# A change to a kernel

A Trainium2 kernel in Tile for eight cores. Each change is traced through the code before it is run; then its result is given, and at the end why.

## The reference

~~~python
import math
import jax, jax.numpy as jnp
from jax import lax
import numpy as np
D_MODEL = 2048
BATCH = 1
SEQ = 256
DEPTH = 1
N_MEM = 256
CONV_WIDTH = D_MODEL // 2
CONV_K = 3
HG_HEADS = 8
HG_KEY_DIM = 128
HG_VAL_DIM = D_MODEL // 2 // HG_HEADS
HG_FWIDTH = HG_HEADS * HG_KEY_DIM
HG_VWIDTH = HG_HEADS * HG_VAL_DIM
HG_CHUNK = 64
LOG_TINY = 1e-30
MEM_HEADS = 4
MEM_HEAD_DIM = D_MODEL // 2 // MEM_HEADS
MEM_WIDTH = MEM_HEADS * MEM_HEAD_DIM
BRANCH_WIDTH = D_MODEL // 2
N_BRANCH = 3
FFN_DIM = 256 * (-(-8 * D_MODEL // (3 * 256)))
RMS_EPS = 1e-6
IN_SPLITS = [CONV_WIDTH, CONV_WIDTH, CONV_WIDTH,
             HG_FWIDTH, HG_FWIDTH, HG_VWIDTH, HG_VWIDTH,
             MEM_WIDTH,
             D_MODEL, D_MODEL, D_MODEL]
N_IN = sum(IN_SPLITS)
kernel_name = 'hybrid_conv_hgrn2_memxattn_block'
def rms_norm(x, w):
    xf = x.astype(jnp.float32)
    y = xf * lax.rsqrt(jnp.mean(xf * xf, axis=-1, keepdims=True) + RMS_EPS)
    return (y * w.astype(jnp.float32)).astype(x.dtype)
def causal_dwconv3(u, w):
    s = u.shape[1]
    up = jnp.pad(u, ((0, 0), (CONV_K - 1, 0), (0, 0)))
    return up[:, :s] * w[0] + up[:, 1:s + 1] * w[1] + up[:, 2:] * w[2]
def hgrn2_chunked(q, k, v, log_f):
    bsz, s, h, dk = q.shape
    dv = v.shape[-1]
    n = s // HG_CHUNK
    def chunks(a):
        a = a.astype(jnp.float32).reshape(bsz, n, HG_CHUNK, h, a.shape[-1])
        return jnp.moveaxis(a, 1, 0)
    qc, kc, vc = chunks(q), chunks(k), chunks(v)
    bc = jnp.cumsum(chunks(log_f), axis=2)
    mask = jnp.tril(jnp.ones((HG_CHUNK, HG_CHUNK), dtype=bool))[None, :, :, None, None]
    def step(state, inp):
        qi, ki, vi, bi = inp
        o_inter = jnp.einsum('bchk,bhkv->bchv', qi * jnp.exp(bi), state)
        diff = bi[:, :, None] - bi[:, None, :]
        decay = jnp.where(mask, jnp.exp(jnp.minimum(diff, 0.0)), 0.0)
        scores = jnp.einsum('bihk,bijhk,bjhk->bhij', qi, decay, ki)
        o_intra = jnp.einsum('bhij,bjhv->bihv', scores, vi)
        b_last = bi[:, -1]
        k_to_end = ki * jnp.exp(b_last[:, None] - bi)
        state = jnp.exp(b_last)[..., None] * state + jnp.einsum('bjhk,bjhv->bhkv', k_to_end, vi)
        return state, o_inter + o_intra
    s0 = jnp.zeros((bsz, h, dk, dv), jnp.float32)
    _, o = lax.scan(step, s0, (qc, kc, vc, bc))
    return jnp.moveaxis(o, 0, 1).reshape(bsz, s, h, dv)
def setup_float32(seed: int = 0) -> dict:
    key = jax.random.key(0)
    ks = jax.random.split(key, 20)
    def nrm(k, shape, scale):
        return jax.random.normal(k, shape, jnp.float32) * scale
    def gain(k):
        return 1.0 + nrm(k, (DEPTH, D_MODEL), 0.02)
    return {
        'x': nrm(ks[0], (BATCH, SEQ, D_MODEL), 1.0),
        'mem': nrm(ks[1], (BATCH, N_MEM, D_MODEL), 1.0),
        'w_in': nrm(ks[2], (DEPTH, D_MODEL, N_IN), D_MODEL ** -0.5),
        'conv_mix_w': nrm(ks[3], (DEPTH, CONV_K, CONV_WIDTH), CONV_K ** -0.5),
        'hg_lower_bounds': nrm(ks[4], (DEPTH, HG_FWIDTH), 0.1),
        'hg_norm_w': 1.0 + nrm(ks[5], (DEPTH, HG_VWIDTH), 0.02),
        'w_mem_kv': nrm(ks[6], (DEPTH, D_MODEL, 2 * MEM_WIDTH), D_MODEL ** -0.5),
        'w_branch': nrm(ks[7], (DEPTH, N_BRANCH, BRANCH_WIDTH, D_MODEL), BRANCH_WIDTH ** -0.5),
        'w_out': nrm(ks[8], (DEPTH, D_MODEL, D_MODEL), D_MODEL ** -0.5),
        'norm_mix_pre': gain(ks[9]),
        'norm_mix_post': gain(ks[10]),
        'norm_mem': gain(ks[11]),
        'norm_ffn_pre': gain(ks[12]),
        'norm_ffn_post': gain(ks[13]),
        'w_ffn_up': nrm(ks[14], (DEPTH, D_MODEL, 2 * FFN_DIM), D_MODEL ** -0.5),
        'conv_ffn_w': nrm(ks[15], (DEPTH, CONV_K, FFN_DIM), CONV_K ** -0.5),
        'conv_ffn_b': nrm(ks[16], (DEPTH, FFN_DIM), 0.01),
        'w_ffn_down': nrm(ks[17], (DEPTH, FFN_DIM, D_MODEL), FFN_DIM ** -0.5),
    }
def reference_float32(x, mem, w_in, conv_mix_w, hg_lower_bounds, hg_norm_w, w_mem_kv, w_branch, w_out,
              norm_mix_pre, norm_mix_post, norm_mem, norm_ffn_pre, norm_ffn_post,
              w_ffn_up, conv_ffn_w, conv_ffn_b, w_ffn_down):
    bsz, s, _ = x.shape
    dt = x.dtype
    lb_soft = jax.nn.softmax(hg_lower_bounds.astype(jnp.float32), axis=0)
    lb_all = jnp.cumsum(lb_soft, axis=0) - lb_soft[0]
    split_idx = list(np.cumsum(IN_SPLITS)[:-1])
    for l in range(DEPTH):
        h = rms_norm(x, norm_mix_pre[l])
        proj = jnp.einsum('bsd,dn->bsn', h, w_in[l])
        (cb, cc, cv, hq, hf, hi, hg, mq, ga, gb, gm) = jnp.split(proj, split_idx, axis=-1)
        y_a = cb * causal_dwconv3(cc * cv, conv_mix_w[l])
        q = jax.nn.silu(hq).reshape(bsz, s, HG_HEADS, HG_KEY_DIM) * (HG_KEY_DIM ** -0.5)
        lb = jnp.clip(lb_all[l], 0.0, 1.0).reshape(HG_HEADS, HG_KEY_DIM)
        zf = hf.astype(jnp.float32).reshape(bsz, s, HG_HEADS, HG_KEY_DIM)
        log_f = jnp.logaddexp(jnp.log(lb + LOG_TINY), jnp.log1p(-lb) + jax.nn.log_sigmoid(zf))
        k = -jnp.expm1(log_f)
        vin = hi.reshape(bsz, s, HG_HEADS, HG_VAL_DIM)
        o = hgrn2_chunked(q, k, vin, log_f)
        o = o * lax.rsqrt(jnp.mean(o * o, axis=-1, keepdims=True) + RMS_EPS)
        o = o * hg_norm_w[l].astype(jnp.float32).reshape(HG_HEADS, HG_VAL_DIM)
        y_b = (o.reshape(bsz, s, HG_VWIDTH) * jax.nn.silu(hg.astype(jnp.float32))).astype(dt)
        mh = rms_norm(mem, norm_mem[l])
        mk, mv = jnp.split(jnp.einsum('bmd,dn->bmn', mh, w_mem_kv[l]), 2, axis=-1)
        qh = mq.reshape(bsz, s, MEM_HEADS, MEM_HEAD_DIM)
        kh = mk.reshape(bsz, N_MEM, MEM_HEADS, MEM_HEAD_DIM)
        vh = mv.reshape(bsz, N_MEM, MEM_HEADS, MEM_HEAD_DIM)
        sc = jnp.einsum('bshd,bmhd->bhsm', qh, kh).astype(jnp.float32) * (MEM_HEAD_DIM ** -0.5)
        p = jax.nn.softmax(sc, axis=-1).astype(dt)
        y_m = jnp.einsum('bhsm,bmhd->bshd', p, vh).reshape(bsz, s, MEM_WIDTH)
        merged = (jax.nn.sigmoid(ga) * jnp.einsum('bsc,cd->bsd', y_a, w_branch[l, 0])
                  + jax.nn.sigmoid(gb) * jnp.einsum('bsc,cd->bsd', y_b, w_branch[l, 1])
                  + jax.nn.sigmoid(gm) * jnp.einsum('bsc,cd->bsd', y_m, w_branch[l, 2]))
        mix_out = jnp.einsum('bsd,de->bse', merged, w_out[l])
        x = x + rms_norm(mix_out, norm_mix_post[l])
        h2 = rms_norm(x, norm_ffn_pre[l])
        up_g, up_v = jnp.split(jnp.einsum('bsd,df->bsf', h2, w_ffn_up[l]), 2, axis=-1)
        act = jax.nn.gelu(causal_dwconv3(up_g, conv_ffn_w[l]) + conv_ffn_b[l], approximate=True) * up_v
        ffn_out = jnp.einsum('bsf,fd->bsd', act, w_ffn_down[l])
        x = x + rms_norm(ffn_out, norm_ffn_post[l])
    return x
_drawn_inputs = setup_float32
def setup_float32(seed=0):
    import zlib
    import numpy as np
    out = dict(_drawn_inputs(seed))
    spreads = {}
    factors = {'hg_norm_w': 27.154,
     'norm_mix_post': 3.478,
     'norm_mem': 8.0,
     'norm_ffn_pre': 3.504,
     'norm_ffn_post': 16.631,
     'conv_ffn_b': 24.296}
    for name, (base, spread) in spreads.items():
        noise = np.random.default_rng([zlib.crc32(name.encode()), seed]).standard_normal(out[name].shape)
        drawn = base * np.exp(spread * noise) if base else spread * noise
        out[name] = __import__('jax').numpy.asarray(drawn.astype(out[name].dtype))
    for name, factor in factors.items():
        out[name] = (out[name] * factor).astype(out[name].dtype)
    return out
def setup_inputs():
    return {k: jnp.asarray(v).astype(jnp.bfloat16) for k, v in setup_float32(0).items()}
def reference(**inputs):
    out = reference_float32(**{k: v.astype(jnp.float32) for k, v in inputs.items()})
    return jax.tree.map(lambda v: v.astype(jnp.bfloat16), out)
~~~

## The kernel

This version passes the check below. Parts that the changes do not touch are left out, as marked.

~~~python
import numpy as np
import concourse.bass as bass
from concourse import mybir
from concourse.libnrt import CoreAddress, get_dma_mask_from_physical
F32 = mybir.dt.float32
BF = mybir.dt.bfloat16
I8 = mybir.dt.int8
ACTF = mybir.ActivationFunctionType
ALU = mybir.AluOpType
AX = mybir.AxisListType
ALL = ("core_a", "core_b", "hbm")
GROUPS = [list(range(8))]
EPS = 1e-6
TINY = 1e-30
LN2 = 0.6931471805599453
def input_shard_spec():
    return {
        "mem": (None, ALL, None),
        "conv_mix_w": (None, None, ALL),
        "hg_lower_bounds": (None, ALL),
        "hg_norm_w": (None, ALL),
        "w_branch": (None, None, None, ALL),
        "w_out": (None, ALL, None),
        "conv_ffn_w": (None, None, ALL),
        "conv_ffn_b": (None, ALL),
        "w_ffn_down": (None, ALL, None),
    }
def kernel(tc, ins, outs):
    nc = tc.nc
    V, S, PE, GP, SP = nc.vector, nc.scalar, nc.tensor, nc.gpsimd, nc.sync
# ... lines 31 to 41 left out
    with contextlib.ExitStack() as st:
# ... lines 43 to 50 left out
        def ps(shape, dt=F32):
            if ring[0] is not None:
                ring[0] = 1 - ring[0]
            return pp.tile(shape, dt, name="ps", tag="pd" if ring[0] else "ps")
        def big(shape, dt, nm):
            return tp.tile(shape, dt, name=nm, tag="rr", bufs=3)
        warm = cp.tile([128, 512], BF, name="warm")
        V.memset(warm[:], 0.0)
        def keep_warm(n, w=512):
            p = ps([128, 512])
            for _ in range(n):
                PE.matmul(p[:, 0:w], lhsT=warm[:, 0:128], rhs=warm[:, 0:w], start=True, stop=True)
        keep_warm(5)
        idones = cp.tile([128, 256], BF, name="idones")
        ident, ones = idones[:, 0:128], idones[:, 128:256]
        def select(ap, pattern, base, mult, op=ALU.is_ge):
            GP.affine_select(out=ap, in_=ap, pattern=pattern, compare_op=op, fill=0.0, base=base, channel_multiplier=mult)
# ... lines 68 to 70 left out
        stgA = cp.tile([16, 128], BF, name="stgA")
        S.dma_start(out=stgA[:], in_=ins["norm_mix_pre"][0].rearrange("(k p) -> k p", p=128))
        xin = xp.tile([128, 2, 2048], BF, name="xin", tag="x8")
        for t in range(2):
            S.dma_start(out=xin[:, t, 1024:2048], in_=ins["x"][0, 128 * t:128 * t + 128, 1024:2048])
        stf = cp.tile([4, 704], BF, name="stf")
# ... lines 77 to 79 left out
        blk = cp.tile([128, 2, 128], F32, name="blk")
        masks = cp.tile([128, 7, 128], I8, name="masks")
        stg = cp.tile([64, 128], BF, name="stg")
        fo = tp.tile([128, 2, 256], F32, name="fo", tag="fo")
        sc = tp.tile([128, 2, 128], BF, name="sc")
        u = tp.tile([128, 258], F32, name="u")
# ... lines 86 to 108 left out
        def cvec(val, nm):
            t = cp.tile([128, 1], F32, name=nm)
            V.memset(t[:], val)
            return t
        epst, two50, ln50, mhalf = cvec(EPS, "epst"), cvec(2.0 ** -50, "two50"), cvec(-50.0 * LN2, "ln50"), cvec(-0.5, "mhalf")
        zero = cvec(0.0, "zero")
        onesf = cp.tile([128, 128], F32, name="onesf")
        V.memset(onesf[:], 1.0)
        bulk = []
        ready = {}
        def load(dst, src, after=None, depth=2, last=True):
            i = SP.dma_start(out=dst, in_=src)
            if after is not None:
                tc.add_manual_dep(i.ins, after.ins.name,
                                  mybir.DependencyInfo(mybir.DependencyClass.Sync, mybir.DependencyReason.DATA),
                                  reason="behind an exchange")
            if len(bulk) >= 7:
                tc.add_manual_dep(i.ins, bulk[-depth].ins.name,
                                  mybir.DependencyInfo(mybir.DependencyClass.Sync, mybir.DependencyReason.DATA),
                                  reason="few bulk loads in flight")
            if last:
                bulk.append(i)
        def chunk(name):
            return wp.tile([128, 16, 256], BF, name=name, tag="w")
        def cols(name, src, off, depth=2):
            t = chunk(name)
            r = src[:, bass.ds(off, 256)].rearrange("(k p) n -> p k n", p=128)
            for h in range(2):
                load(t[:, 8 * h:8 * h + 8, :], r[:, 8 * h:8 * h + 8, :], None, depth)
            return t
        memo = tp.tile([128, 512], BF, name="memo", tag="m1")
        def load_x(t, h):
            load(xin[:, t, 1024 * h:1024 * h + 1024], ins["x"][0, 128 * t:128 * t + 128, 1024 * h:1024 * h + 1024])
# ... lines 142 to 148 left out
        rF = cp.tile([128, 256], F32, name="rF")
        rI = cp.tile([128, 256], F32, name="rI")
        rQ, rG, rV, rCB, rCC, rCV = [cp.tile([128, 256], BF, name="r" + n) for n in ("Q", "G", "V", "CB", "CC", "CV")]
        kT = cp.tile([128, 2, 256], BF, name="kT")
        kR = tp.tile([128, 2, 256], BF, name="kR", tag="m3")
        vA, vB = [tp.tile([128, 256], BF, name=n, tag=g) for n, g in (("vA", "ym"), ("vB", "yb"))]
        qT = cp.tile([128, 2, 256], BF, name="qT")
        yr = [cp.tile([128, 8, 256], BF, name="yr%d" % b) for b in range(3)]
        mixr = [cp.tile([128, 8, 256], BF, name="mixr%d" % t) for t in range(2)]
        h2r = [cp.tile([128, 2, 8, 8, 16], BF, name="h2r%d" % t) for t in range(2)]
        mT = xp.tile([128, 8, 8, 32], BF, name="mT", tag="x8")
# ... lines 160 to 162 left out
        def pair_send(slot, sends, arrive, count=32):
            sem = cc.sems[slot]
            for arm in tc.SwitchCoreId([mybir.EngineType.Pool], n=128):
                phys = arm.pa.phys
                for dst, src, j in sends(phys % 2):
                    to = CoreAddress.from_physical(phys - phys % 2 + j)
                    cc.remote_dma(dst, src, remote_sem=sem, pid=to.pnc, routing_id=to.rid,
                                  dma_engine_mask=get_dma_mask_from_physical(phys, phys - phys % 2 + j))
            cc.wait_inc(sem, count, acquire=[t for t in arrive])
        def halves(e, even, odd):
            return lambda par: [((odd if par else even)[:], e[:, j, :], j) for j in range(2)]
        junk = big([128, 2048], BF, "junk")
        def trans(h, t):
            pts = [ps([128, n, 128], BF) for n in (5, 3)]
            for k in range(8):
                kk = 8 * h + k
                PE.transpose(pts[k // 5][:, k % 5, :], xin[:, t, 128 * kk:128 * (kk + 1)], ident)
            V.tensor_tensor(hT[:, 8 * h:8 * h + 5, 128 * t:128 * (t + 1)], pts[0][:],
                            gx[:, 8 * h:8 * h + 5].unsqueeze(2).to_broadcast([128, 5, 128]), ALU.mult)
            for k in range(3):
                kk = 8 * h + 5 + k
                S.activation(hT[:, kk, 128 * t:128 * (t + 1)], pts[1][:, k, :], ACTF.Copy, scale=gx[:, kk:kk + 1])
        def squares(h, t, on_act):
            v = xin[:, t, 1024 * h:1024 * h + 1024]
            if on_act:
                S.activation(junk[:, 0:1024], v, ACTF.Square, accum_out=ssh[:, h, t:t + 1])
            else:
                V.scalar_tensor_tensor(junkv[:, 0:1024], v, 1.0, v, ALU.mult, ALU.mult, accum_out=ssh[:, h, t:t + 1])
        pstA = ps([128, 16], BF)
        PE.transpose(pstA[:], stgA[:], ident[0:16, 0:16])
        gx = cp.tile([128, 16], F32, name="gx")
        V.tensor_copy(gx[:], pstA[:])
        hT = tp.tile([128, 16, 256], BF, name="hT", tag="hT")
        ssx = cp.tile([128, 2], F32, name="ssx")
        ssh = cp.tile([128, 2, 2], F32, name="ssh")
        junkv = big([128, 2048], BF, "junkv")
        ssm = cp.tile([128, 1], F32, name="ssm")
        rm = cp.tile([128, 1], F32, name="rm")
        FT = [(384, 64), (448, 128), (576, 128), (0, 128), (128, 128), (256, 128)]
        def proj2(w, rhs, between={}):
            p = [ps([128, 256]) for _ in range(2)]
            for h in range(2):
                for c in range(2):
                    for k in range(8 * h, 8 * h + 8):
                        PE.matmul(p[c][:], lhsT=w[:, k, 128 * c:128 * c + 128], rhs=rhs(k), start=(k == 0), stop=(k == 15))
                    if 2 * h + c in between:
                        between[2 * h + c]()
            return p
        def xk(k):
            return hT[:, k, :]
        par = cp.tile([128, 64], F32, name="par")
        gm = par[:, 16:32]
        rt = cp.tile([128, 2], F32, name="rt")
        dg = tp.tile([128, 2, 128], F32, name="dg")
        mnb = tp.tile([128, 512], BF, name="mnb", tag="m2")
        def stats():
            pst = ps([128, 64], BF)
            PE.transpose(pst[:], stg[:], ident[0:64, 0:64])
            S.activation(rt[:], ssx[:], ACTF.Ln, bias=epst[:], scale=1.0 / 2048)
            S.activation(rt[:], rt[:], ACTF.Exp, scale=-0.5)
            for t in range(2):
                V.tensor_scalar(dg[:, t, :], ident, rt[:, t:t + 1], None, ALU.mult)
            V.tensor_copy(par[:], pst[:])
        def mem_stats():
            prm = ps([128, 1])
            PE.matmul(prm[:], lhsT=blk[:, 0, :], rhs=ssm[:], start=True, stop=True)
            S.activation(rm[:], prm[:], ACTF.Ln, bias=epst[:])
            S.activation(rm[:], rm[:], ACTF.Exp, scale=-0.5)
        def mem_part():
# ... lines 232 to 236 left out
            for k in range(4):
                V.tensor_tensor(ms.rearrange("p (q k) t -> p k t q", q=4)[:, k, :, :],
                                pmt[:].rearrange("p k (t q) -> p k t q", q=4)[:, k, :, :],
                                gm.rearrange("p (q k) -> p k q", q=4)[:, k, :].unsqueeze(1).to_broadcast([128, 32, 4]),
                                ALU.mult)
            ready["ms"] = GP.tensor_copy(ms8[:, 2:8, :].rearrange("p (h j) f -> p h (j f)", j=2),
                                        ms8[:, 0:2, :].rearrange("p j f -> p (j f)").unsqueeze(1).to_broadcast([128, 3, 512]))
            n_ = cc.remote_dma_broadcast_einops(
# ... lines 245 to 258 left out
        def scaled(p, dt, middle=None):
            e = big([128, 2, 256], dt, "e") if dt == F32 else t2.tile([128, 2, 256], dt, name="e")
            for c in range(2):
                ready["e"] = V.tensor_tensor(e[:, c, :], p[c][:], Rx[:], ALU.mult)
                if c == 0 and middle is not None:
                    middle()
            return e
        lb = cp.tile([128, 8], F32, name="lb")
# ... lines 267 to 275 left out
        Rx = cp.tile([128, 256], F32, name="Rx")
        def spread():
            pr = ps([128, 256])
            PE.matmul(pr[:], lhsT=onesf[:], rhs=dg[:].rearrange("p a b -> p (a b)"), start=True, stop=True)
            S.copy(Rx[:], pr[:])
            e1 = scaled(p1, F32)
            S.activation(junk[:, 0:512], memo[:], ACTF.Square, accum_out=ssm[:])
            pair_send(0, halves(e1, rF, rI), [rF[:], rI[:]])
        p2 = proj2(wP2, xk, {0: spread, 2: mem_stats})
        e2 = scaled(p2, BF, lambda: V.tensor_scalar(mnb[:], memo[:], rm[:], None, ALU.mult))
        pair_send(1, halves(e2, rQ, rG), [rQ[:], rG[:]])
        ready2 = ready["e"]
        def t1(nm, shape=(128, 256), dt=F32):
            return tp.tile(list(shape), dt, name=nm, tag=nm)
        def silu_a(z):
            zc = t2.tile([128, 256], F32, name="zc", tag="f1", bufs=4)
            V.tensor_scalar(zc[:], z, -40.0, None, ALU.max)
            S.activation(zc[:], zc[:], ACTF.Exp, scale=-1.0)
            S.activation(zc[:], zc[:], ACTF.Ln, bias=1.0)
            S.activation(zc[:], zc[:], ACTF.Exp, scale=-1.0)
            return zc
# ... lines 297 to 302 left out
        wP3 = chunk("wP3")
        for h, dep in enumerate((ready2, ready["ms"])):
            load(wP3[:, 8 * h:8 * h + 8, :],
                 w_mkv[bass.ds(parity * 1024, 1024), bass.ds(hd * 256 + 1024 * h, 256)].rearrange("(k p) n -> p k n", p=128), dep)
# ... lines 307 to 328 left out
        X = tp.tile([128, 7, 256], F32, name="X", tag="X")
        G = tp.tile([128, 7, 256], BF, name="G", tag="G")
        def decay(l, w, eng=None):
            eng = eng or V
            nb = 128 // w
            bv = bt[:].rearrange("p (n h w) -> p n h w", h=2, w=w)
            xv = X[:, l, :].rearrange("p (n h w) -> p n h w", h=2, w=w)
            ref = bv[:, :, 0, w - 1:w].to_broadcast([128, nb, w])
            eng.tensor_tensor(xv[:, :, 0, :], ref, bv[:, :, 0, :], ALU.subtract)
            eng.tensor_tensor(xv[:, :, 1, :], bv[:, :, 1, :], ref, ALU.subtract)
        def pair_gram(l, w):
            def vw(t):
                return t.rearrange("p (n h w) -> p n h w", h=2, w=w)
            xv, gv = vw(X[:, l, :]), vw(G[:, l, :])
            V.tensor_tensor(gv[:, :, 0, :], xv[:, :, 0, :], vw(kt[:])[:, :, 0, :], ALU.mult)
            V.tensor_tensor(gv[:, :, 1, :], xv[:, :, 1, :], vw(qt[:])[:, :, 1, :], ALU.mult)
        zq = silu_a(rQ[:])
        LW = (64, 32, 16, 8, 4, 2)
        nref = cp.tile([128, 2], F32, name="nref")
# ... lines 348 to 375 left out
        e4 = scaled(p4, BF)
        pair_send(3, lambda p: [(rCB[:], e4[:, j, :], j) if p else
                                (qT[:].rearrange("p a b -> p (a b)"), e4[:].rearrange("p a b -> p (a b)"), j)
                                for j in range(2)], [qT[:], rCB[:]])
# ... lines 380 to 392 left out
        def tok_major(src, dst):
            p = ps([128, 2, 128], BF)
            for t in range(2):
                PE.transpose(p[:, t, :], src[:, 128 * t:128 * t + 128], ident)
            S.copy(dst[:], p[:])
# ... lines 398 to 414 left out
        def mem_proj(h):
            p = ps([128, 2, 256])
            for c in range(2):
                for k in range(8):
                    PE.matmul(p[:, c, :], lhsT=wP3[:, 8 * h + k, 128 * c:128 * c + 128], rhs=mT[:, :, k, :],
                              start=(k == 0), stop=(k == 7))
            e = t2.tile([128, 2, 256], BF, name="e")
            S.copy(e[:], p[:])
            return p, e
        pk, ek = mem_proj(0)
        pair_send(2, lambda p: [(kR[:].rearrange("p a b -> p (a b)"), ek[:].rearrange("p a b -> p (a b)"), 1 - p)], [kR[:]], 16)
        tok_major(rIb, vt)
        grams()
        pv, ev = mem_proj(1)
        pair_send(13, lambda p: [((vB if p else vA)[:], ev[:, j, :], j) for j in range(2)], [vA[:], vB[:]])
        def keep_scores(l):
            V.copy_predicated(sc[:], masks[:, l, :].unsqueeze(1).to_broadcast([128, 2, 128]), pgs[l // 2][:, l % 2, :, :])
        gt = [cp.tile([128, 3, 2, 128], BF, name="gt%d" % t) for t in range(2)]
        def gate(zg, b, c, tok):
            sl = slice(128 * tok, 128 * tok + 128)
            p = ps([128, 128])
            for k in range(16):
                PE.matmul(p[:], lhsT=wG[b][:, k, 128 * c:128 * c + 128], rhs=hT[:, k, sl], start=(k == 0), stop=(k == 15))
            V.tensor_tensor(zg[:, b, c, :], p[:], Rx[:, sl], ALU.mult)
        zg0 = tp.tile([128, 3, 2, 128], F32, name="zg", tag="zg")
        zg1 = tp.tile([128, 3, 2, 128], F32, name="zg1", tag="zg1")
        for l in range(7):
            keep_scores(l)
        sgg = tp.tile([128, 256], F32, name="sgg", tag="m2")
        V.scalar_tensor_tensor(sgg[:], rG[:], 1.0, zs[:], ALU.mult, ALU.mult)
        def gather_y(b, src):
            sem = cc.sems[5 + b]
            n = cc.remote_dma_broadcast_einops(yr[b][:], src[:], remote_sem=sem, repeat="R p f -> S p R f")
            cc.wait_inc(sem, n, acquire=[yr[b][:]])
# ... lines 449 to 459 left out
        ro = tp.tile([128, 256], F32, name="ro", tag="m1")
# ... lines 461 to 463 left out
        yb = tp.tile([128, 256], BF, name="yb", tag="Lf")
# ... lines 465 to 477 left out
        for t in range(2):
            mx = t2.tile([128, 1], F32, name="mx")
            V.reduce_max(mx[:], pscs[t][:], axis=AX.X)
            V.tensor_scalar(mx[:], mx[:], -1.0 / 16, None, ALU.mult)
            pe_ = t2.tile([128, 256], F32, name="pe_", tag="f1", bufs=4)
            sm = t2.tile([128, 1], F32, name="sm")
# ... lines 484 to 486 left out
        for pe_, sm in pes:
            V.reciprocal(sm[:], sm[:])
            pb = t2.tile([128, 256], BF, name="pb", tag="hb", bufs=3)
# ... lines 490 to 498 left out
        fpar = cp.tile([128, 64], F32, name="fpar")
        V.tensor_copy(fpar[0:64, 0:4], psf[0:64, 0:4])
        V.tensor_copy(fpar[:, 4:24], psf[:, 4:24])
        pT = tp.tile([128, 2, 256], BF, name="pT", tag="m3")
# ... lines 503 to 511 left out
        ym = tp.tile([128, 256], BF, name="ym", tag="l2")
# ... lines 513 to 518 left out
        gb = tp.tile([128, 6, 258], F32, name="gb", tag="X")
        V.memset(gb[:, :, 0:2], 0.0)
        upr = w_up.rearrange("(k p) n -> p k n", p=128)
        wUx = [wp.tile([128, 8, 384], BF, name="wUx%d" % q, tag="w") for q in range(2)]
        wUh = [wp.tile([128, 6, 640], BF, name="wUh%d" % q, tag="w") for q in range(3)]
        wUv = [wp.tile([128, 8, 384], BF, name="wUv%d" % q, tag="w") for q in range(2)]
        def up_load(dst, k0, nk, c0, n, after=None):
            load(dst, upr[:, k0:k0 + nk, bass.ds(pid * 704 + c0, n)], after, 3)
        def up_x(q, after=None, hs=(0, 4)):
            for h in hs:
                up_load(wUx[q][:, h:h + 4, :], 8 * q + h, 4, 0, 384, after)
        def up_h(q, h, after=None, part=None):
            nk = 4 if q == 2 else 6
            a, b = (0, nk) if part is None else ((0, 3), (3, 6))[part]
            up_load(wUh[q][:, a:b, 320 * h:320 * h + 320], 6 * q + a, b - a, 5632 * h + 384, 320, after)
        def up_v(hs, after=None):
            for h, q in hs:
                up_load(wUv[h][:, q:q + 4, :], 8 * h + q, 4, 5632, 384, after)
        wX = big([128, 16, 128], BF, "wX")
        def adjoin(q, copy):
            nk = 4 if q == 2 else 6
            copy(wX[:, 6 * q:6 * q + nk, :].rearrange("p k (s c) -> p k s c", s=2),
                 wUh[q][:, 0:nk, :].rearrange("p k (s c) -> p k s c", s=2)[:, :, :, 0:64])
        def up_w(c0, value, k):
            if c0 < 384:
                return (wUv if value else wUx)[k // 8][:, k % 8, c0:c0 + 128]
            if c0 == 384:
                return wX[:, k, :]
            w = wUh[min(k // 6, 2)][:, k - 6 * min(k // 6, 2), :]
            return w[:, c0 - 384 + 320 * value:c0 - 256 + 320 * value]
        wD = []
        def down_load(c):
            t = chunk("wD%d" % c) if c < 2 else tp.tile([128, 16, 256], BF, name="wD2", tag="hT")
            tv = t[:].rearrange("p a b -> p (a b)").rearrange("p (k n) -> p k n", k=2)
            for k in range(2):
                wD.append(tv[:, k, :])
                r0, n = FT[2 * c + k]
                if n == 64:
                    src = w_dn[r0:r0 + n, :].rearrange("p (g c) -> p g c", g=8)
                    for i in range(2):
                        load(tv[64 * i:64 * i + 64, k, 0:1024].rearrange("p (g c) -> p g c", g=8),
                             src[:, :, 128 * i:128 * i + 128], ready["hs"], 4)
                else:
                    load(tv[0:n, k, :], w_dn[r0:r0 + n, :], ready["hs"], 4)
        up_x(0, None, (0,))
        gains = {}
        xres = cp.tile([128, 2, 256], BF, name="xres")
        def gain(name):
            gains[name] = cp.tile([128, 256], BF, name="r_" + name)
            src = ins[name][0:1, :].rearrange("o (g c) -> o g c", g=8).to_broadcast([16, 8, 256])
            load(gains[name][:], src, None, 4, False)
        def residual(t):
            load(xres[:, t, :], ins["x"][0, bass.ds(pid * 16 + 128 * t, 16), :].rearrange("t (g c) -> (t g) c", g=8),
                 None, 4, False)
# ... lines 573 to 577 left out
        def send_parts(part, rr, slot):
            n = cc.remote_dma_broadcast_einops(
                rr, part[:], remote_sem=cc.sems[slot], rearrange="R (S t) (g c) -> S (t g) R c",
                sizes=dict(S=8, t=16, g=8, c=256))
            cc.wait_inc(cc.sems[slot], n, acquire=[rr])
        def sum_parts(rr):
            pm = ps([128, 256])
            for r in range(8):
                PE.matmul(pm[:], lhsT=ident, rhs=rr[:, r, :], start=(r == 0), stop=(r == 7))
            return pm
        def rstd_a(v, bufs=2):
            sq = t2.tile([128, 256], BF, name="sqj", tag="hb", bufs=3)
            ss = t2.tile([128, 1], F32, name="ssq", tag="ssq%d" % bufs, bufs=bufs)
            S.activation(sq[:, 0:v.shape[1]], v, ACTF.Square, accum_out=ss[:])
            return ss
        def rstd_b(*ss, pr=None):
            pr = ps([128, 1]) if pr is None else pr
            for i, v in enumerate(ss):
                PE.matmul(pr[:], lhsT=blk[:, 1, :], rhs=v[:], start=(i == 0), stop=(i == len(ss) - 1))
            return pr
        def rstd_c(pr, on_act):
            r = t2.tile([128, 1], F32, name="rsd")
            if on_act:
                S.activation(r[:], pr[:], ACTF.Abs_reciprocal_sqrt, bias=epst[:])
            else:
                V.tensor_scalar(r[:], pr[:], EPS, None, ALU.add)
                GP.tensor_tensor(r[:], r[:], mhalf[:], ALU.pow)
            return r
        x1 = tp.tile([128, 2, 256], F32, name="x1", tag="fo")
        def merge_start():
            return ps([128, 2, 2, 128]), ps([128, 2, 128])
        def merge_b(t, c, b, pm):
            ts = slice(128 * t, 128 * t + 128)
            if t == 0:
                dst = pm[1][:, c, :] if b == 2 else pm[0][:, b, c, :]
            else:
                key = (2, c) if b == 2 else b
                if key not in pm:
                    pm[key] = ps([128, 128] if b == 2 else [128, 2, 128])
                dst = pm[key][:] if b == 2 else pm[key][:, c, :]
            for k in range(8):
                w = wBr[b][:, (8 if b == 1 else 0) + k, 128 * c:128 * c + 128]
                PE.matmul(dst, lhsT=w, rhs=yr[b][:, k, ts], start=(k == 0), stop=(k == 7))
        def weigh_a(t, pm):
            pr = t2.tile([128, 3, 2, 128], F32, name="mpr", bufs=1)
            V.scalar_tensor_tensor(pr[:, 0:2, :, :], gt[t][:, 0:2, :, :], 1.0, pm[0][:], ALU.add, ALU.mult)
            return pr
        def weigh_s(pr):
            V.tensor_tensor(pr[:, 0, :, :], pr[:, 0, :, :], pr[:, 1, :, :], ALU.add)
        def weigh_b(t, pm, pr):
            V.scalar_tensor_tensor(pr[:, 2, :, :], gt[t][:, 2, :, :], 1.0, pm[1][:], ALU.add, ALU.mult)
        def weigh_c(pr, mg):
            V.tensor_tensor(mg[:], pr[:, 0, :, :], pr[:, 2, :, :], ALU.add)
        def send_cols(part, dst, c0, w, sem):
            rr = dst.rearrange("p r f -> p (r f)")[:, 8 * c0:8 * (c0 + w)].rearrange("p (r c) -> p r c", r=8)
            n = cc.remote_dma_broadcast_einops(
                rr, part[:, 8 * c0:8 * (c0 + w)], remote_sem=sem, rearrange="R (S t) (g c) -> S (t g) R c",
                sizes=dict(S=8, t=16, g=8, c=w))
            return c0, w, rr, sem, n
        def sum_cols(pm, c0, w, rr, sem, n_, o=None):
            o = c0 if o is None else o
            cc.wait_inc(sem, n_, acquire=[rr])
            for r in range(8):
                PE.matmul(pm[:, o:o + w], lhsT=ident, rhs=rr[:, r, :], start=(r == 0), stop=(r == 7))
        def mix_out(t, mg):
# ... lines 643 to 645 left out
            def mm(k, h, g0, ng, p):
                rhs = wOv[:, k, :].rearrange("p (g c) -> p g c", g=8)[:, g0:g0 + ng, 128 * h:128 * h + 128]
                PE.matmul(p[:], lhsT=mg[:, k, :], rhs=rhs, start=(k == 0), stop=(k == 1))
# ... lines 649 to 651 left out
            for h, g0, ng, eng, p in units:
                mm(1, h, g0, ng, p)
                o = part[:, 1024 * h:1024 * h + 1024].rearrange("p (g c) -> p g c", g=8)[:, g0:g0 + ng, :]
                if eng is S:
                    ready["part"] = S.mul(o, p[:], 0.5)
                else:
                    V.tensor_scalar(o, p[:], 0.5, None, ALU.mult)
# ... lines 659 to 661 left out
        def chain1(t, sends, fill=None):
            pg = t2.tile([128, 256], F32, name="pg", tag="f1", bufs=4)
# ... lines 664 to 668 left out
            else:
# ... lines 670 to 674 left out
                a = t2.tile([128, 6, 128], F32, name="sumh", tag="mpr", bufs=1)
                q = [t2.tile([128, 2, 128], F32, name="sumq", tag="f1", bufs=4) for _ in range(2)]
# ... lines 677 to 706 left out
            h2 = t2.tile([128, 256], BF, name="h2", tag="hb", bufs=3)
# ... lines 708 to 715 left out
            hs = t2.tile([128, 2, 8, 16], BF, name="hs")
            for c in range(2):
                ready["hs"] = V.tensor_copy(hs[:, c, :, :], pt[:, c, :].rearrange("p (t g) -> p g t", g=8))
                sem = cc.sems[(10 if c == 0 else 16) + t]
                dst = h2r[t][:, c, :, :, :].rearrange("p r g t -> p r (g t)")
                n = cc.remote_dma_broadcast_einops(dst, hs[:, c, :, :].rearrange("p g t -> p (g t)"),
                                                   remote_sem=sem, repeat="R p f -> S p R f")
                cc.wait_inc(sem, n, acquire=[dst])
            yield
        mg0 = t2.tile([128, 2, 128], BF, name="mg")
# ... lines 726 to 737 left out
        def fill0():
            weigh_1(0)
            merge_b(1, 0, 1, pm1)
            merge_b(1, 1, 1, pm1)
            merge_b(1, 0, 2, pm1)
        wa1 = t2.tile([128, 3, 2, 128], F32, name="mpr", bufs=1)
        mg1 = t2.tile([128, 2, 128], BF, name="mg")
        def weigh_1(b):
            V.scalar_tensor_tensor(wa1[:, b, :, :], gt[1][:, b, :, :], 1.0, pm1[b][:], ALU.add, ALU.mult)
        def weigh_2(c):
            V.scalar_tensor_tensor(wa1[:, 2, c, :], gt[1][:, 2, c, :], 1.0, pm1[2, c][:], ALU.add, ALU.mult)
            V.tensor_tensor(mg1[:, c, :], wa1[:, 0, c, :], wa1[:, 2, c, :], ALU.add)
        ch = chain1(0, mix_out(0, mg0), fill0)
        up_load(wUx[0][:, 6:8, :], 6, 2, 0, 384, ready["part"])
        up_x(1, ready["part"])
        up_h(0, 0, ready["part"])
        up_load(wUh[0][:, 0:5, 320:640], 0, 5, 5632 + 384, 320, ready["part"])
        S.activation(gt[1][:, 0:2, :, :], zg1[:, 0:2, :, :], ACTF.Tanh, scale=0.5)
        S.activation(gt[1][:, 2, 0, :], zg1[:, 2, 0, :], ACTF.Tanh, scale=0.5)
        gate(zg1, 2, 1, 1)
        pm1 = {}
        S.activation(gt[1][:, 2, 1, :], zg1[:, 2, 1, :], ACTF.Tanh, scale=0.5)
        S.preload_act_table_set("abs_reciprocal_sqrt_and_small")
        merge_b(1, 0, 0, pm1)
        next(ch)
        merge_b(1, 1, 0, pm1)
        for _ in range(3):
            next(ch)
        weigh_1(1)
        weigh_s(wa1)
        next(ch)
        merge_b(1, 1, 2, pm1)
        weigh_2(0)
        next(ch)
        weigh_2(1)
        next(ch)
        up_load(wUh[0][:, 5:6, 320:640], 5, 1, 5632 + 384, 320, ready["hs"])
        up_load(wUh[1][:, 0:1, 0:320], 6, 1, 384, 320, ready["hs"])
        ch1 = chain1(1, mix_out(1, mg1))
        up_load(wUh[1][:, 1:6, 0:320], 7, 5, 384, 320, ready["part"])
        up_h(1, 1, ready["part"])
        for h in range(2):
            up_h(2, h, ready["part"])
        up_v(((0, 0), (0, 4)))
        ffnr = xp.tile([128, 2, 8, 256], BF, name="ffnr", tag="x8")
        fr = xp.tile([128, 2, 8, 256], BF, name="fr", tag="x8")
        act = tp.tile([128, 2, 6, 128], BF, name="act", tag="G")
        def up_tile(t, c0, value, p=None, ks=range(16)):
            p = ps([128, 128])[:] if p is None else p
            for k in ks:
                PE.matmul(p.rearrange("p (r t) -> p r t", r=8), lhsT=up_w(c0, value, k),
                          rhs=h2r[t][:, k % 2, :, k // 2, :], start=(k == 0), stop=(k == 15))
            return p
        conv0, value0 = {}, {}
        def taps0(c):
            return lambda: conv0[c][0]()
        def gelu0(c):
            return lambda: conv0[c][1]()
        def up_half(t, between):
            b0 = 128 * t
            ge = tp.tile([128, 6, 128], F32, name="ge", tag="zg1" if t else "zg")
            pv = {}
            late = []
            def flush():
                while late:
                    late.pop()()
            def gate_out(c, p):
                n = FT[c][1]
                if n == 64:
                    pv[c] = p
                    value0[0] = lambda: value_out(0, p)
                S.copy(gb[0:n, c, 2 + b0:130 + b0], p[0:n, :])
                cv_ = ge[0:n, c, :]
                def tap(i):
                    return fpar[0:n, 4 * c + i:4 * c + i + 1]
                S.activation(cv_, p[0:n, :], ACTF.Identity, bias=fpar[0:n, 4 * c + 3:4 * c + 4], scale=tap(2))
                flush()
                def taps():
                    for j in (1, 0):
                        V.scalar_tensor_tensor(cv_, gb[0:n, c, b0 + j:b0 + j + 128], tap(j), cv_, ALU.mult, ALU.add)
                def gelu():
                    S.activation(cv_, cv_, ACTF.Gelu_apprx_tanh)
                if t:
                    taps()
                    late.append(gelu)
                else:
                    conv0[c] = taps, gelu
            def value_out(c, p):
                n = FT[c][1]
                for o in range(0, 128, n):
                    V.tensor_tensor(act[o:o + n, t, c, :], p[128 - n:128, :], ge[0:n, c, :], ALU.mult)
            def group(name, cs, value, splits):
                ptiles = [ps([128, 128])[:] for _ in cs] if len(splits) > 1 else [None] * len(cs)
                for s, ks in enumerate(splits):
                    for j, c in enumerate(cs):
                        ptiles[j] = up_tile(t, FT[c][0], value, ptiles[j], ks)
                        between(name, s, j, 0)
                        if s == len(splits) - 1:
                            if name == "v" and t == 0:
                                value0[c] = lambda c=c, p=ptiles[j]: value_out(c, p)
                            else:
                                (value_out if value else gate_out)(c, ptiles[j])
                            between(name, s, j, 1)
                    yield
            r16 = range(16)
            whole = [r16]
            if t == 0:
                yield from group("g", (3, 4, 5), False, [r16[0::2], r16[1::2]])
                thirds = [r16[:6], r16[6:12], r16[12:]]
                gh = group("h", (1, 2), False, thirds)
                gv = group("v", (1, 2), True, thirds)
                gz = group("z", (0,), False, thirds)
                for g in (gh, gv, gz) * 3:
                    next(g)
                yield from group("x", (3, 4, 5), True, [r16[:4], r16[4:8], r16[8:12], r16[12:]])
            else:
                yield from group("g", (3, 4, 5), False, [r16[0::2], r16[1::2]])
                yield from group("h", (1, 2, 0), False, whole)
                yield from group("v", (1,), True, whole)
                flush()
                value_out(0, pv[0])
                yield from group("w", (2,), True, whole)
                yield from group("x", (3, 4, 5), True, whole)
        def down_start():
            return [pp.tile([128, 512], F32, name="pd", tag="pd") for _ in range(4)]
        def down_mm(t, pds, c, q, dst=None, piece=(0, 64)):
            if FT[c][1] == 64:
                a, n, o = 64 * (q // 2), 128, 64 * (q % 2)
            else:
                a, n, o = 0, 256, 64 * q
            b = a + FT[c][1]
            c0, w = piece
            dst = pds[q][:] if dst is None else dst
            rhs = wD[c][a:b, 0:8 * n].rearrange("p (g c) -> p g c", g=8)[:, :, o + c0:o + c0 + w]
            PE.matmul(dst.rearrange("p (g c) -> p g c", c=w), lhsT=act[a:b, t, c, :], rhs=rhs,
                      start=(c == 0), stop=(c == 5))
        def down_out(pds, q, dst):
            p = pds[q][:].rearrange("p (g c) -> p g c", g=8)
            return S.copy(dst, p) if q % 2 == 0 else V.tensor_copy(dst, p)
        def down_part(t, pds, cs):
            for c in cs:
                for q in (0, 2, 1, 3):
                    down_mm(t, pds, c, q)
        def down_end(t, pds):
            part = big([128, 2048], BF, "part")
            for q in range(4):
                for c in (4, 5):
                    down_mm(t, pds, c, q)
                down_out(pds, q, part[:].rearrange("p (g c) -> p g c", g=8)[:, :, 64 * q:64 * q + 64])
            return part
        def down_tail(pds, between):
            part = big([128, 2048], BF, "parts")
            last = [ps([128, 256]) for _ in range(2)]
            for q in (0, 2, 1):
                down_mm(1, pds, 0, q)
            for i in range(2):
                down_mm(1, pds, 0, 3, last[i][:], (32 * i, 32))
            for c in (1, 2, 3):
                for q in range(2):
                    down_mm(1, pds, c, q)
                if c == 3:
                    between()
            pa = part[:, 0:1024].rearrange("p (g c) -> p g c", g=8)
            for q in range(2):
                for c in (4, 5):
                    down_mm(1, pds, c, q)
                down_out(pds, q, pa[:, :, 64 * q:64 * q + 64])
            sends = [send_cols(part, ffnr[:, 1, :, :], 0, 128, cc.sems[1])]
            for c in range(1, 6):
                down_mm(1, pds, c, 2)
            down_out(pds, 2, part[:, 1024:1536].rearrange("p (g c) -> p g c", g=8))
            sends.append(send_cols(part, ffnr[:, 1, :, :], 128, 64, cc.sems[5]))
            for i in range(2):
                for c in range(1, 6):
                    down_mm(1, pds, c, 3, last[i][:], (32 * i, 32))
                ready["part"] = (V.tensor_copy, S.copy)[i](part[:, 1536 + 256 * i:1792 + 256 * i], last[i][:])
                sends.append(send_cols(part, ffnr[:, 1, :, :], 192 + 32 * i, 32, cc.sems[(6, 9)[i]]))
            return sends
        CUTS = ((0, 32), (32, 64), (64, 96), (96, 128))
        def finish(t, pm, *ss):
            pr = rstd_b(*ss)
            pg = t2.tile([128, 256], F32, name="pg", tag="f1", bufs=4)
            c = 0
            for p in pm:
                e = c + p.shape[1]
                V.tensor_tensor(pg[:, c:e], p, gains["norm_ffn_post"][:, c:e], ALU.mult)
                c = e
            r = rstd_c(pr, True)
            fin = t2.tile([128, 256], BF, name="fin", tag="hb", bufs=3)
            ready["fin%d" % t] = V.scalar_tensor_tensor(fin[:], pg[:], r[:], x1[:, t, :], ALU.mult, ALU.add)
            cuts = CUTS if t else ((0, 128),)
            for i, (a, b) in enumerate(cuts):
                sem = cc.sems[(3, 4, 7, 8, 9)[i] if t else 2]
                n = cc.remote_dma_broadcast_einops(fr[a:b, t, :, :], fin[a:b, :], remote_sem=sem, repeat="R p f -> S p R f")
                cc.wait_inc(sem, n, acquire=[fr[a:b, t, :, :]])
        def store(t, a, b, eng, after=None):
            dst = out[0, 128 * t:128 * t + 128, :].rearrange("(R t) (g c) -> t g R c", R=8, g=8)[a // 8:b // 8]
            i = eng.dma_start(out=dst.rearrange("t g R c -> (t g) R c"), in_=fr[a:b, t, :, :])
            if after is not None:
                tc.add_manual_dep(i.ins, after.ins.name,
                                  mybir.DependencyInfo(mybir.DependencyClass.Sync, mybir.DependencyReason.DATA),
                                  reason="behind an exchange")
        def during_up(*at):
            def step():
                next(ch1)
            todo = {
                ("g", 1, 0, 0): [step],
                ("g", 1, 2, 1): [step, lambda: adjoin(0, V.tensor_copy)],
                ("z", 0, 0, 0): [step, step, step, lambda: adjoin(1, V.tensor_copy)],
                ("v", 1, 1, 0): [step, lambda: S.preload_act_table_set("gelu_apprx_tanh_and_others"),
                                 lambda: adjoin(2, V.tensor_copy), step],
                ("h", 2, 1, 0): [step, lambda: up_v(((1, 0), (1, 4)), ready["hs"]), taps0(3)],
                ("h", 2, 1, 1): [gelu0(3)],
                ("z", 2, 0, 1): [
                                 taps0(1), taps0(2), gelu0(1), gelu0(2)],
                ("x", 1, 1, 0): [lambda: value0[1](), taps0(0), lambda: value0[2](), gelu0(0), lambda: value0[0](),
                                 taps0(4), gelu0(4), taps0(5), gelu0(5)],
            }
            for f in todo.get(at, ()):
                f()
        u0 = up_half(0, during_up)
        for _ in range(4):
            next(u0)
        for c in range(3):
            down_load(c)
        gain("norm_ffn_post")
        hook = [lambda *at: None]
        u1 = up_half(1, lambda *at: hook[0](*at))
        next(u1)
        next(u1)
        for _ in u0:
            pass
        ring[0] = None
        hold.__exit__(None, None, None)
        hold = tc.collective(replica_groups=GROUPS, sems=10, shared_outs=[ffnr[:], fr[:]])
        cc = hold.__enter__()
        pd0, sum0 = [], []
        rr = ffnr[:, 0, :, :]
        def down_0(*at):
            if at == ("h", 0, 2, 1):
                down_part(0, pd0, (0, 1, 2, 3))
            if at == ("v", 0, 0, 1):
                send_parts(down_end(0, pd0), ffnr[:, 0, :, :], 0)
            if at == ("w", 0, 0, 0):
                S.preload_act_table_set("abs_reciprocal_sqrt_and_small")
            if at == ("w", 0, 0, 1):
                sum0.append(big([128, 4, 256], F32, "rsa"))
                for i in (0, 2):
                    V.tensor_tensor(sum0[0][:, i:i + 2, :], rr[:, i:i + 2, :], rr[:, i + 4:i + 6, :], ALU.add)
            if at == ("x", 0, 0, 1):
                a = sum0[0]
                V.tensor_tensor(a[:, 0:2, :], a[:, 0:2, :], a[:, 2:4, :], ALU.add)
                sum0.append(t2.tile([128, 256], F32, name="rsum", tag="f1", bufs=4))
                V.tensor_tensor(sum0[1][:], a[:, 0, :], a[:, 1, :], ALU.add)
                sum0.append(rstd_a(sum0[1][:]))
        hook[0] = down_0
        pd0.extend(down_start())
        for _ in u1:
            pass
        pd1 = down_start()
        sends = down_tail(pd1, lambda: finish(0, [sum0[1][:]], sum0[2]))
        pms, sss = [], []
        for i, a in enumerate(sends):
            if i == 2:
                keep_warm(1, 256)
                store(0, 0, 128, SP, ready["part"])
            if i < 3:
                pms.append(ps([128, a[1] if i < 2 else 64]))
            sum_cols(pms[-1], *a, 32 if i == 3 else 0)
            if i != 2:
                sss.append(rstd_a(pms[-1][:], 3))
        finish(1, [p[:] for p in pms], *sss)
        for i, (a, b) in enumerate(CUTS):
            store(1, a, b, SP)
        hold.__exit__(None, None, None)
~~~

## The check

Each version is built for the chip and then run in the instruction-level simulator with its race detector on. The run must end, and the outputs must be finite and agree with the reference within bounds. A version can fail by a data race, a semaphore race, a deadlock, NaN or inf, wrong values, a read of memory that it has not written, or a refusal by the build. The simulator fills memory that was never written with NaN and refuses most reads of bytes that still belong to an earlier tile. Tile gives a tile its slot at its first write; tiles of one tag take their slots in the order in which the code first writes them, while other ready work may be reordered; a deadlock over slots is found when the kernel is built.

## Change 1, to the kernel above

~~~diff
--- before.py
+++ after.py
@@ -946,7 +946,7 @@
                 ("z", 0, 0, 0): [step, step, step, lambda: adjoin(1, V.tensor_copy)],
                 ("v", 1, 1, 0): [step, lambda: S.preload_act_table_set("gelu_apprx_tanh_and_others"),
                                  lambda: adjoin(2, V.tensor_copy), step],
-                ("h", 2, 1, 0): [step, lambda: up_v(((1, 0), (1, 4)), ready["hs"]), taps0(3)],
+                ("v", 2, 0, 0): [step, lambda: up_v(((1, 0), (1, 4)), ready["hs"]), taps0(3)],
                 ("h", 2, 1, 1): [gelu0(3)],
                 ("z", 2, 0, 1): [
                                  taps0(1), taps0(2), gelu0(1), gelu0(2)],
~~~

### Trace

1. There is one hunk. In the `todo` dictionary of `during_up`, the key `("h", 2, 1, 0)` becomes `("v", 2, 0, 0)`. The list itself is unchanged: `step`, the two `up_v` loads into `wUv[1]` (tag "w"), and `taps0(3)`. The touched data are whatever the last `step` of `ch1` issues, `wUv[1]`, and `ge[:, 3, :]` with `gb[:, 3, :]`. No semaphore index, shape or tag is edited.

2. When does each key fire? `group` calls `between(name, s, j, 0)` after the matmuls of tile j in split s, and `between(name, s, j, 1)` only in the last split, after `gate_out`, `value_out` or the setting of `value0`. For t=0, `gh`, `gv` and `gz` each have three splits, driven by `for g in (gh, gv, gz) * 3: next(g)`. The order is h0, v0, z0, h1, v1, z1, h2, v2, z2. Group v has `cs` (1, 2), so s=2, j=0 exists and the new key does fire, once. It lies in v2, after all of h2.

3. Does the chain still advance in the same order? Steps of `ch1` come at g1 (two keys), z0 (three), v1 (two), then the moved one: eight before and eight after. v1 precedes both h2 and v2, so the sequence of steps is kept. The body of `chain1` is partly left out, but its printed end writes `ready["hs"]`, and the moved list still runs `step` before `up_v`. The count and order close.

4. Can slots shift? The ptiles of h, v and z are allocated at the first `next` of each generator, in the first round. Between the old and new points come `gate_out(2, p)`, the `("h", 2, 1, 1)` entry, and the matmuls of v2 j=0. None of these calls `ps` or first writes a tile of tag "w". Hence the order of first writes per tag and the `ring` toggling stay as they were.

5. Is `wUv[1]` read too early? `up_w` reaches `wUv` only for `value` with `c0 < 384`, which is FT[3], FT[4], FT[5] with c0 = 0, 128, 256. In half 0 those are read in group x. Group v reads c0 = 448 and 576, from `wUh`. Group x starts after z2, so the load still precedes its readers in the code.

6. What of `taps0(3)` against its neighbours? The untouched entry is `("h", 2, 1, 1): [gelu0(3)]`. In the old code, `("h", 2, 1, 0)` ran `taps0(3)` first, then `gate_out(2)`, then `gelu0(3)`. Now h2 finishes with `gelu0(3)`, and `taps0(3)` comes only at v2 j=0. Both names exist, since `conv0[c] = taps, gelu` was set for c=3 in group g, split 1.

7. Follow the data for c=3, n=128. `gate_out` writes `cv_ = ge[0:128, 3, :]` as Identity with `scale=tap(2)` and the bias. The new order then issues `S.activation(cv_, cv_, ACTF.Gelu_apprx_tanh)`, and afterwards two `V.scalar_tensor_tensor` adds of `gb` times `tap(1)` and `tap(0)` onto `cv_`. Could scheduling restore the old order? No: each instruction reads and writes the same `cv_`, so dependency tracking preserves the program order. The result is gelu(w2·u_t + b) + w1·u_{t-1} + w0·u_{t-2}, where the reference needs gelu of the whole sum. No race arises, because the accesses are ordered.

8. Does anything rewrite `ge[:, 3, :]` later? The z2 and x1 entries treat chunks 1, 2, 0, 4, 5, not 3. `value_out(3, p)` in group x multiplies `ge[0:n, 3, :]` by the value into `act[:, 0, 3, :]`. `down_part(0, pd0, (0, 1, 2, 3))` multiplies that by `wD[3]`. So the error enters the FFN sum.

9. How large is it? FT[3] is 128 of 704 features on every core, for tokens 0 to 127. Two taps of typical size 0.58 bypass the nonlinearity, an error comparable with the activation itself. The FFN norm only rescales the row, and `norm_ffn_post` is drawn with factor 16.631, so it is amplified in the output. All operands were written and finite, so no NaN follows. The Gelu table preload at v1 still precedes `gelu0(3)`.

10. Weighing: slots, loads and chain steps close. The swap of gelu and taps for chunk 3 is certain on every schedule. The forecast is a run that ends with finite but wrong outputs for the first 128 tokens.

Verdict before the run: it gives wrong values (chance of passing: 3 in 100).

### Result

The version gave wrong values.

~~~text
AssertionError: relative error 2.200036e-01 > 2e-2
assert 0.22000363923386862 < 0.02
~~~

## Trying a fix

Steps 6 and 7 found this fault: the moved key ("v", 2, 0, 0) puts taps0(3) behind the gelu0(3) of key ("h", 2, 1, 1). The message's relative error, 2.200036e-01, exceeds its bound 2e-2. A repair must place gelu0(3) after taps0(3) and before group x reads chunk 3.

~~~diff
--- before.py
+++ after.py
@@ -948,5 +948,5 @@
                                  lambda: adjoin(2, V.tensor_copy), step],
                 ("v", 2, 0, 0): [step, lambda: up_v(((1, 0), (1, 4)), ready["hs"]), taps0(3)],
-                ("h", 2, 1, 1): [gelu0(3)],
+                ("v", 2, 0, 1): [gelu0(3)],
                 ("z", 2, 0, 1): [
                                  taps0(1), taps0(2), gelu0(1), gelu0(2)],
~~~

The key ("v", 2, 0, 1) fires once, directly after ("v", 2, 0, 0), because split 2 is the last of the thirds. So both taps reach ge[:, 3, :] before the Gelu, and value_out(3) follows only in group x. No tile, semaphore or load is added. The remaining risk is a second fault in the later place of the last chain step or of the wUv[1] loads; their order among first writes looks unchanged, so this weighs little. Chance of passing: 95 in 100.

The patched version passed the check.

The pass confirms that restoring the order of the taps and the gelu for chunk 3 was enough; the patched version was not run on a chip. The patch cures the fault: the arithmetic is right again and no added wait brings it about. It keeps the whole change and gives up only the earlier place of `gelu0(3)` in the code. The key `("v", 2, 1, 0)` would also lie behind the taps and before group x.

## Why change 1 failed

The deciding rule comes from the code and Tile's tracking: accesses to the same bytes of a tile, where at least one of them writes, keep their written order. Before the change, the taps' key fired one `between` call ahead of the gelu's, within the same group "h", and that protected the pair. A chip would execute the same wrong arithmetic, so it is harmed too (not run).

The trace in hindsight. The forecast was right, and by the real cause. Step 6 decided it by noticing that the unmoved `gelu0(3)` entry now fires before `taps0(3)`; step 7 turned that into the wrong formula and excluded a race.

Recounted: eight calls of `step` come up to and including the moved entry (one, one, three, two, one); 64 plus five times 128 gives 704; 3 to the power -0.5 is 0.58.

Step 3 leaned partly on the left-out body of `chain1`. The patched version keeps the same moved key, so the moved `step` and `up_v` loads pass the check there. That supports steps 3 to 5 in the simulator. Step 9's size estimate was rough, and the run measured the error of the output as a whole.

To carry over. When a callback moves to another key of an interleaved schedule, list the firing order of every key and check each pair that touches the same bytes and of which at least one writes, here the taps before the gelu, because dependency tracking preserves a wrong written order as faithfully as a right one.
